# A change to a kernel

A Trainium2 kernel in Tile for eight cores. Each change is traced through the code before it is run; then its result is given, and at the end why.

## The inputs

From the reference program:

~~~python
D_MODEL = 1024
BATCH = 1
SEQ = 512
DEPTH = 2
N_HEADS = 16
HEAD_DIM = D_MODEL // N_HEADS
D_FF = ((8 * D_MODEL // 3 + 127) // 128) * 128
CONV_WIDTH = 3
CHUNK = 64
Q_BLOCK = 128
N_A_LAYERS = DEPTH // 2
N_B_LAYERS = DEPTH - N_A_LAYERS
RMS_EPS = 1e-6
FORGET_BIAS = 3.0
kernel_name = "yoco_stickbreak_fox_convffn"
_drawn_inputs = setup_float32
def setup_float32(seed: int = 0) -> dict:
    key = jax.random.key(0)
    ks = jax.random.split(key, 20)
    D, F, H = D_MODEL, D_FF, N_HEADS
    def w(k, shape, fan_in):
        return jax.random.normal(k, shape, jnp.float32) * fan_in ** -0.5
    def gain(k, shape):
        return 1.0 + 0.1 * jax.random.normal(k, shape, jnp.float32)
    return {
        "x": jax.random.normal(ks[0], (BATCH, SEQ, D), jnp.float32),
        "sb_pre_g": gain(ks[1], (N_A_LAYERS, D)),
        "sb_w_qkv": w(ks[2], (N_A_LAYERS, D, 3 * D), D),
        "sb_w_o": w(ks[3], (N_A_LAYERS, D, D), D),
        "sb_post_g": gain(ks[4], (N_A_LAYERS, D)),
        "kv_norm_g": gain(ks[5], (D,)),
        "w_kvf": w(ks[6], (D, 2 * D + H), D),
        "b_f": FORGET_BIAS + 0.5 * jax.random.normal(ks[7], (H,), jnp.float32),
        "fox_pre_g": gain(ks[8], (N_B_LAYERS, D)),
        "fox_w_q": w(ks[9], (N_B_LAYERS, D, D), D),
        "fox_w_o": w(ks[10], (N_B_LAYERS, D, D), D),
        "fox_post_g": gain(ks[11], (N_B_LAYERS, D)),
        "ffn_pre_g": gain(ks[12], (DEPTH, D)),
        "w_up": w(ks[13], (DEPTH, D, 2 * F), D),
        "conv_w": w(ks[14], (DEPTH, CONV_WIDTH, 2 * F), CONV_WIDTH),
        "conv_b": 0.02 * jax.random.normal(ks[15], (DEPTH, 2 * F), jnp.float32),
        "w_down": w(ks[16], (DEPTH, F, D), F),
        "ffn_post_g": gain(ks[17], (DEPTH, D)),
    }
def setup_float32(seed=0):
    import zlib
    import numpy as np
    out = dict(_drawn_inputs(seed))
    spreads = {}
    factors = {}
    for name, (base, spread) in spreads.items():
        noise = np.random.default_rng([zlib.crc32(name.encode()), seed]).standard_normal(out[name].shape)
        drawn = base * np.exp(spread * noise) if base else spread * noise
        out[name] = __import__('jax').numpy.asarray(drawn.astype(out[name].dtype))
    for name, factor in factors.items():
        out[name] = (out[name] * factor).astype(out[name].dtype)
    return out
def setup_inputs():
    return {k: jnp.asarray(v).astype(jnp.bfloat16) for k, v in setup_float32(0).items()}
~~~

## The kernel

This version passes the check below.

~~~python
from concourse import bass, mybir
BF = mybir.dt.bfloat16
F16 = mybir.dt.float16
F32 = mybir.dt.float32
AF = mybir.ActivationFunctionType
OP = mybir.AluOpType
AX = mybir.AxisListType
D, S, H, HD, F, KD = 1024, 512, 16, 64, 2816, 8
FC = F // 8
EPS = 1e-6
NEG = -1e30
GROUPS = [list(range(8))]
NCH = 2
T = S // NCH
TC = T // 8
MT = [(0, 128), (128, 128), (256, 96)]
I32 = mybir.dt.int32
LNEXP = "natural_log_exp_and_others"
def input_shard_spec():
    return {}
def pack_blocks(c):
    t0, t1 = c * T, (c + 1) * T
    segs = []
    for j in range(t1 // 128):
        lo = max(j * 128, t0)
        segs.append((j, lo - t0, t1 - lo))
    banks = []
    for j, lo, w in segs:
        for b in banks:
            if sum(x[2] for x in b) + w <= 512:
                b.append((j, lo, w))
                break
        else:
            banks.append([(j, lo, w)])
    return banks
def kernel(tc, ins, outs):
    nc = tc.nc
    out = outs[0]
    PE, ACT, DVE, POOL, SP = nc.tensor, nc.scalar, nc.vector, nc.gpsimd, nc.sync
    mm = PE.matmul
    NB = T // 128
    import contextlib
    st = contextlib.ExitStack()
    with st:
        sb = st.enter_context(tc.sbuf_pool(name="sb", bufs=1))
        wk = st.enter_context(tc.sbuf_pool(name="wk", bufs=2))
        psp = st.enter_context(tc.psum_pool(name="psp", bufs=6))
        psx = st.enter_context(tc.psum_pool(name="psx", bufs=2))
        def ps(dt=F32):
            return psp.tile([128, 512 if dt == F32 else 1024], dt, name="ps", tag="ps")
        def aux(dt=F32):
            return psx.tile([128, 512 if dt == F32 else 1024], dt, name="aux", tag="aux")
        def many(name, shape):
            return [sb.tile(shape, BF, name=f"{name}{c}") for c in range(NCH)]
        r_o = [many(f"ro{l}", [128, 8, TC]) for l in range(2)]
        r_x = [many(f"rx{l}", [128, 8, KD, TC]) for l in range(3)]
        r_y = [[many(f"ry{l}{q}", [128, 8, 4 * TC]) for q in range(2)] for l in range(2)]
        r_f = many("rf", [128, 8, D * TC // 128])
        shared = [t[:] for grp in r_o for t in grp]
        shared += [t[:] for a in r_x for t in a]
        shared += [t[:] for a in r_y for b in a for t in b]
        shared += [t[:] for t in r_f]
        cc = st.enter_context(
            tc.collective(replica_groups=GROUPS, shared_outs=shared, sems=len(shared))
        )
        sem_iter = iter(cc.sems)
        def allgather(dst, src):
            s = next(sem_iter)
            cc.remote_dma_broadcast_einops(dst, src, remote_sem=s, repeat="R p f -> S p R f")
            cc.wait_inc(s, 16, acquire=[dst])
        def alltoall(dst, src):
            s = next(sem_iter)
            cc.remote_dma_broadcast_einops(dst, src, remote_sem=s, rearrange="R p S f -> S p R f")
            cc.wait_inc(s, 16, acquire=[dst])
        x = ins["x"]
        xt = [None] * 4
        def load_x(i):
            t = wk.tile([128, D], BF, name=f"xt{i}", tag="k2", bufs=4)
            SP.dma_start(out=t[:], in_=x[0, i * 128:(i + 1) * 128, :])
            xt[i] = t
        def g2(name):
            a = ins[name]
            a = a[:] if len(a.shape) == 1 else a[:, :]
            return a.flatten().rearrange("(k c) -> k c", c=128)
        for i in range(4):
            load_x(i)
        prm0 = sb.tile([8, 128], BF, name="prm0")
        prm = sb.tile([128, 128], BF, name="prm")
        DVE.memset(prm[:], 0.0)
        ACT.dma_start(out=prm0[:], in_=g2("sb_pre_g"))
        pid = SP.partition_id()
        w_qkv = sb.tile([128, KD, 3, 128], BF, name="w_qkv", tag="wq")
        for i in range(3):
            SP.dma_start(out=w_qkv[:, :, i, :],
                         in_=ins["sb_w_qkv"][0, :, bass.ds(pid * 128 + i * D, 128)].rearrange("(k p) f -> p k f", p=128))
        zero = sb.tile([128, 512], BF, name="zero")
        DVE.memset(zero[:], 0.0)
        def warm(n, w=512):
            p = ps()
            for _ in range(n):
                mm(p[:, 0:w], zero[:, 0:128], zero[:, 0:w], start=True, stop=True)
        eps = sb.tile([128, 1], F32, name="eps")
        POOL.memset(eps[:], EPS)
        def const(name, dt, fill, op, other, pattern=-1):
            t = sb.tile([128, 128], dt, name=name)
            POOL.memset(t[:], other)
            if op is not None:
                POOL.affine_select(out=t[:], in_=t[:], compare_op=op, fill=fill, base=0,
                                   pattern=[[pattern, 128]], channel_multiplier=-pattern)
            return t
        ident = const("ident", BF, 1.0, OP.not_equal, 0.0)
        onef = const("onef", F32, None, None, 1.0)
        msb = const("msb", BF, NEG, OP.is_gt, 0.0, 1)
        ntri = const("ntri", F16, 0.0, OP.is_ge, -1.0)
        nones = const("nones", F16, None, None, -1.0)
        ones = const("ones", BF, None, None, 1.0 / D)
        one1 = const("one1", BF, None, None, 1.0)
        mfx = const("mfx", BF, NEG, OP.is_ge, 0.0)
        mfxt = const("mfxt", BF, NEG, OP.is_ge, 0.0, 1)
        tri = const("tri", F32, 0.0, OP.is_ge, 1.0, 1)
        def after(inst, prev, cls=mybir.DependencyClass.NoSync):
            tc.add_manual_dep(inst.ins, prev.ins.name,
                              mybir.DependencyInfo(cls, mybir.DependencyReason.DATA), reason="order")
        class Table:
            load, users = None, []
        def table(name):
            t = ACT.preload_act_table_set(name)
            for u in Table.users + ([Table.load] if Table.load else []):
                after(t, u)
            Table.load, Table.users = t, []
        def act(*a, **k):
            i = ACT.activation(*a, **k)
            after(i, Table.load)
            Table.users.append(i)
            return i
        table("softplus")
        pending = []
        def gate(inst, n=1):
            for _ in range(n):
                if pending:
                    d = pending.pop(0)()
                    if inst is not None:
                        after(d, inst, mybir.DependencyClass.Sync)
        row = 8
        for name in ("sb_post_g", "kv_norm_g", "fox_pre_g", "fox_post_g", "ffn_pre_g", "ffn_post_g"):
            a = g2(name)
            n = a.shape[0]
            SP.dma_start(out=prm[row:row + n, :], in_=a)
            row += n
        assert row == 72
        xo = []
        for c in range(NCH):
            t = sb.tile([TC, D], BF, name=f"xo{c}")
            SP.dma_start(out=t[:], in_=x[0, bass.ds(pid * TC + c * T, TC), :])
            xo.append(t)
        def w_load(name, dst, src):
            pending.append(lambda: SP.dma_start(out=dst, in_=src))
        def load_o(name):
            t = sb.tile([128, KD, D], BF, name="t_" + name, tag="wo")
            for h in range(4):
                w_load(name, t[:, 2 * h:2 * h + 2, :],
                       ins[name][0, h * 256:(h + 1) * 256, :].rearrange("(k p) f -> p k f", p=128))
            return t
        def load_up(l):
            t = sb.tile([128, KD, 2, FC], BF, name=f"w_up{l}")
            for h in range(2):
                for g in range(2):
                    w_load("up", t[:, 4 * h:4 * h + 4, g, :],
                           ins["w_up"][l, h * 512:(h + 1) * 512, bass.ds(pid * FC + g * F, FC)].rearrange(
                               "(k p) f -> p k f", p=128))
            return t
        def load_dn(l):
            t = sb.tile([128, 3, D], BF, name=f"w_dn{l}")
            w = ins["w_down"][l]
            w_load("dn", t[:, 0:2, :], w[bass.ds(pid * FC, 256), :].rearrange("(m p) f -> p m f", m=2))
            w_load("dn", t[0:96, 2, :], w[bass.ds(pid * FC + 256, 96), :])
            return t
        w_o0 = load_o("sb_w_o")
        gate(None, 4)
        cw = ins["conv_w"][:, :, :].rearrange("l t (g f) -> (l t g) f", g=2)
        SP.dma_start(out=prm[72:96, :], in_=cw[:, bass.ds(pid * FC, 256)].rearrange("a (m c) -> a m c", m=2))
        SP.dma_start(out=prm[96:108, 0:96], in_=cw[:, bass.ds(pid * FC + 256, 96)])
        cb = ins["conv_b"][:, :].rearrange("l (g f) -> (l g) f", g=2)
        SP.dma_start(out=prm[108:116, :], in_=cb[:, bass.ds(pid * FC, 256)].rearrange("a (m c) -> a m c", m=2))
        SP.dma_start(out=prm[116:120, 0:96], in_=cb[:, bass.ds(pid * FC + 256, 96)])
        bfb = sb.tile([128, 2], BF, name="bfb")
        SP.dma_start(out=bfb[:], in_=ins["b_f"][bass.ds(pid * 2, 2)].partition_broadcast(128))
        w_up0 = load_up(0)
        gate(None, 4)
        w_dn0 = load_dn(0)
        w_kv = sb.tile([128, KD, 386], BF, name="w_kv", tag="wq")
        for dst, name, off in ((128, "w_kvf", D), (258, "fox_w_q", 0), (0, "w_kvf", 0)):
            a = ins[name] if name == "w_kvf" else ins[name][0]
            w_load("kv", w_kv[:, :, dst:dst + 128],
                   a[:, bass.ds(pid * 128 + off, 128)].rearrange("(k p) f -> p k f", p=128))
        w_load("kv", w_kv[:, :, 256:258],
               ins["w_kvf"][:, bass.ds(pid * 2 + 2 * D, 2)].rearrange("(k p) f -> p k f", p=128))
        w_o1 = load_o("fox_w_o")
        w_up1 = load_up(1)
        w_dn1 = load_dn(1)
        par = sb.tile([128, 128], F32, name="par")
        gpre = sb.tile([128, 8], F32, name="gpre")
        def load_gpre():
            pp = aux(BF)
            PE.transpose(pp[:, 0:8], prm0[:], ident[0:8, 0:8])
            DVE.tensor_copy(gpre[:], pp[:, 0:8])
        def fold_qk(k):
            DVE.tensor_scalar(w_qkv[:, k, 0:2], w_qkv[:, k, 0:2], gpre[:, k:k + 1], None, OP.mult)
        def fold_v():
            for k in range(KD):
                POOL.tensor_scalar(w_qkv[:, k, 2], w_qkv[:, k, 2], gpre[:, k:k + 1], None, OP.mult)
        taps = [sb.tile([128, 3, 2, 3, 128], BF, name=f"taps{l}") for l in range(2)]
        def load_taps(l, eng, prev):
            for m in range(3):
                n = MT[m][1]
                for g in range(2):
                    for t in range(3):
                        after(eng.tensor_scalar(taps[l][0:n, m, g, t, :], ident[0:n, :], tap(l, t, g, m), None, OP.mult),
                              prev)
        def load_par():
            pp = aux(BF)
            PE.transpose(pp[:, 0:128], prm[:], ident[:])
            DVE.tensor_copy(par[:], pp[:, 0:128])
        def gain(r):
            return par[:, r:r + 8].unsqueeze(2).to_broadcast([128, 8, TC])
        def tap(l, t, g, m):
            r = 72 + ((l * 3 + t) * 2 + g) * 2 + m if m < 2 else 96 + (l * 3 + t) * 2 + g
            return par[0:MT[m][1], r:r + 1]
        def cbias(l, g, m):
            r = 108 + (l * 2 + g) * 2 + m if m < 2 else 116 + l * 2 + g
            return par[0:MT[m][1], r:r + 1]
        kv_folds = []
        def fold_kv(n, prev):
            for i in range(len(kv_folds), min(len(kv_folds) + n, 2 * KD)):
                k = i // 2
                lo, hi, row = (0, 258, 16) if i % 2 == 0 else (258, 386, 24)
                d = DVE.tensor_scalar(w_kv[:, k, lo:hi], w_kv[:, k, lo:hi], par[:, row + k:row + k + 1], None, OP.mult)
                after(d, prev)
                kv_folds.append(d)
        def newton_rsqrt(v, n, tg):
            w = wk.tile([128, 4, n], F32, name="nw" + tg)
            y, a = w[:, 0, :], w[:, 1, :]
            DVE.tensor_scalar(y.bitcast(I32), v.bitcast(I32), -0.5, 1597463007.0, OP.mult, OP.add)
            for it in range(2):
                DVE.scalar_tensor_tensor(a, y, -0.5, y, OP.mult, OP.mult)
                DVE.tensor_tensor(a, a, v, OP.mult)
                y2 = w[:, 2 + it, :]
                DVE.scalar_tensor_tensor(y2, a, 1.5, y, OP.add, OP.mult)
                y = y2
            return y
        aT = [sb.tile([128, KD, T], BF, name=f"aT{c}") for c in range(NCH)]
        xs = sb.tile([128, 4], F32, name="xs")
        rbc = sb.tile([128, S], F32, name="rbc")
        def x_sq(i):
            junk = wk.tile([128, D], BF, name="junk", tag="jk")
            if i % 2 == 0:
                ACT.activation(junk[:], xt[i][:], AF.Square, accum_out=xs[:, i:i + 1])
            else:
                DVE.scalar_tensor_tensor(junk[:], xt[i][:], 1.0, xt[i][:], OP.mult, OP.mult,
                                         accum_out=xs[:, i:i + 1])
        def x_tr(i):
            p = ps(BF)
            for k in range(KD):
                PE.transpose(p[:, k * 128:(k + 1) * 128], xt[i][:, k * 128:(k + 1) * 128], ident[:])
            return p
        def x_cp(i, p):
            c, b = i // NB, i % NB
            pv = p[:].rearrange("p (k t) -> p k t", k=KD)
            if i == 0:
                DVE.tensor_copy(aT[c][:, :, b * 128:(b + 1) * 128], pv)
            else:
                ACT.copy(aT[c][:, :, b * 128:(b + 1) * 128], pv)
        def x_newton():
            DVE.tensor_scalar(xs[:], xs[:], 1.0 / D, EPS, OP.mult, OP.add)
            return newton_rsqrt(xs[:], 4, "x")
        def x_bc(c, r):
            p = aux()
            for b in range(NB):
                i = c * NB + b
                dgf = wk.tile([128, 128], F32, name="dgf")
                if c == 0:
                    ACT.mul(dgf[:], ident[:], r[:, i:i + 1])
                else:
                    DVE.tensor_scalar(dgf[:], ident[:], r[:, i:i + 1], None, OP.mult)
                mm(p[:, b * 128:(b + 1) * 128], onef[:], dgf[:], start=True, stop=True)
            ACT.copy(rbc[:, c * T:(c + 1) * T], p[:, 0:T])
        hT = []
        def init_h():
            for c in range(NCH):
                p = aux(BF)
                for k in range(KD):
                    PE.transpose(p[:, k * TC:(k + 1) * TC], xo[c][:, k * 128:(k + 1) * 128], ident[0:TC, 0:TC])
                h = sb.tile([128, KD, TC], F32, name=f"h{c}")
                i = DVE.tensor_copy(h[:], p[:, 0:KD * TC].rearrange("p (k t) -> p k t", k=KD))
                hT.append(h)
            return i
        def proj(name, c, w_of, rhs_of, out_of):
            p = ps()
            for k in range(KD):
                mm(p[:, 0:T], w_of(k), rhs_of(c, k), start=k == 0, stop=k == KD - 1)
            t = sb.tile([128, T], BF, name=f"{name}{c}")
            out_of(t[:], p[:, 0:T])
            return t
        def rhs_a(c, k):
            return aT[c][:, k, :]
        def scaled(c, s):
            def f(o, p):
                DVE.scalar_tensor_tensor(o, p, s, rbc[:, c * T:(c + 1) * T], OP.mult, OP.mult)
            return f
        def v_proj(c, lhs_of, w_of, n, p):
            for b in range(NB):
                for k in range(KD):
                    for lo, hi, lhs in lhs_of(c, b):
                        mm(p[lo:hi, b * n:(b + 1) * n], lhs(k), w_of(k), start=k == 0, stop=k == KD - 1,
                           skip_group_check=True)
            return p
        def sb_scores(c, qT, kT):
            banks = pack_blocks(c)
            where = {}
            z, L = {}, {}
            for bi in reversed(range(len(banks))):
                for h in range(2):
                    hp = slice(h * 64, h * 64 + 64)
                    p = ps()
                    o = 0
                    for (j, lo, w) in banks[bi]:
                        where[j] = (bi, o, lo, w)
                        kc, kj = (j * 128) // T, (j * 128) % T
                        mm(p[:, o:o + w], kT[kc][hp, kj:kj + 128], qT[c][hp, lo:lo + w],
                           start=o == 0, stop=True, skip_group_check=True)
                        if j * 128 >= c * T:
                            mm(p[:, o:o + 128], ident[:], msb[:], start=False, stop=True, skip_group_check=True)
                        o += w
                    lt = wk.tile([128, 512], F16, name=f"L{c}{h}{bi}", bufs=1)
                    act(lt[:, 0:o], p[:, 0:o], AF.Softplus)
                    z[h, bi], L[h, bi] = p, lt
            return banks, where, z, L
        def sb_weights(c, state):
            banks, where, z, L = state
            W = {}
            for bi in reversed(range(len(banks))):
                for h in range(2):
                    p = z[h, bi]
                    o_all = sum(s[2] for s in banks[bi])
                    for (j, lo, w) in banks[bi]:
                        _, o, _, _ = where[j]
                        mm(p[:, o:o + w], ntri[:], L[h, bi][:, o:o + w], start=False, stop=True, skip_group_check=True)
                        for j2, (b2, o2, lo2, w2) in where.items():
                            if j2 > j:
                                mm(p[:, o + lo2 - lo:o + lo2 - lo + w2], nones[:], L[h, b2][:, o2:o2 + w2],
                                   start=False, stop=True, skip_group_check=True)
                    wt = wk.tile([128, 512], BF, name=f"W{c}{h}{bi}", tag="w1", bufs=8)
                    act(wt[:, 0:o_all], p[:, 0:o_all], AF.Exp)
                    W[h, bi] = wt
            return where, W
        def sb_values(c, state, vT):
            where, W = state
            po = aux()
            js = sorted(where)
            for j in js:
                for h in range(2):
                    hp = slice(h * 64, h * 64 + 64)
                    bi, o, lo, w = where[j]
                    vc, vj = (j * 128) // T, j % NB
                    mm(po[hp, lo:lo + w], vT[vc][:, vj, hp], W[h, bi][:, o:o + w],
                       start=j == 0, stop=j == js[-1], skip_group_check=True)
            o_sb = wk.tile([128, T], BF, name="o_sb")
            i = DVE.tensor_copy(o_sb[:], po[:, 0:T])
            return o_sb, i
        FB = sb.tile([128, 2, S], F32, name="FB")
        Fcol = sb.tile([128, S // 128, 2], F32, name="Fcol")
        def forget(c, pv):
            f = wk.tile([128, NB, 2], F32, name="f")
            DVE.tensor_tensor(f[:], pv[:, 0:NB * 130].rearrange("p (b f) -> p b f", f=130)[:, :, 128:130],
                              bfb[:].unsqueeze(1).to_broadcast([128, NB, 2]), OP.add)
            e = wk.tile([128, NB, 2], F32, name="e")
            ACT.activation(e[:], f[:], AF.Abs)
            act(e[:], e[:], AF.Exp, scale=-1.0)
            act(e[:], e[:], AF.Ln, bias=1.0)
            nl = wk.tile([128, NB, 2], F32, name="nl")
            DVE.scalar_tensor_tensor(nl[:], f[:], 0.0, e[:], OP.min, OP.subtract)
            p = ps()
            for b in range(NB):
                for h in range(2):
                    t = wk.tile([128, 128], F32, name="trn", bufs=4)
                    DVE.tensor_scalar(t[:], tri[:], nl[:, b, h:h + 1], -1.0, OP.mult, OP.mult)
                    mm(p[:, (b * 2 + h) * 128:(b * 2 + h + 1) * 128], onef[:], t[:], start=True, stop=True)
            pc = ps()
            DVE.tensor_scalar(nl[:], nl[:], -1.0, None, OP.mult)
            for b in range(NB):
                mm(pc[:, b * 2:b * 2 + 2], tri[:], nl[:, b, :], start=True, stop=True)
            for b in range(NB):
                j = c * NB + b
                pb = p[:, b * 256:(b + 1) * 256].rearrange("p (h t) -> p h t", h=2)
                o = FB[:, :, j * 128:(j + 1) * 128]
                if j == 0:
                    DVE.tensor_copy(o, pb)
                    DVE.tensor_copy(Fcol[:, j, :], pc[:, b * 2:b * 2 + 2])
                else:
                    carry = FB[:, :, j * 128 - 1:j * 128]
                    DVE.tensor_tensor(o, pb, carry.to_broadcast([128, 2, 128]), OP.add)
                    DVE.tensor_tensor(Fcol[:, j, :], pc[:, b * 2:b * 2 + 2], FB[:, :, j * 128 - 1], OP.add)
        def fox(c, qT, kT, vT, mid=lambda: None):
            mx = wk.tile([128, 2, NB], F32, name="mx")
            dgs = {}
            for h in range(2):
                hp = slice(h * 64, h * 64 + 64)
                for b in range(NB):
                    w = (c * NB + b + 1) * 128
                    p = ps()
                    for kc in range(c + 1):
                        n = min(T, w - kc * T)
                        mm(p[:, kc * T:kc * T + n], qT[c][hp, b * 128:(b + 1) * 128], kT[kc][hp, 0:n],
                           start=kc == 0, stop=True, skip_group_check=True)
                    mm(p[:, w - 128:w], ident[:], mfx[:], start=False, stop=True, skip_group_check=True)
                    lg = wk.tile([128, 512], F32, name="lg", tag="jk")
                    DVE.tensor_tensor_reduce(lg[:, 0:w], p[:, 0:w], FB[:, h, 0:w], 1.0, -3e38, OP.add, OP.max,
                                             mx[:, h, b:b + 1])
                    dg = wk.tile([128, 128], BF, name="dg", bufs=4)
                    DVE.tensor_scalar(dg[:], ident[:], mx[:, h, b:b + 1], -1.0, OP.mult, OP.mult)
                    dgs[h, b] = dg
            filled = mid()
            zs = {}
            banks = pack_blocks(c)
            for h in range(2):
                hp = slice(h * 64, h * 64 + 64)
                for bi, bank in enumerate(banks):
                    p = zs[h, bi] = ps()
                    o = 0
                    for (j, lo, w) in bank:
                        kc, kj = (j * 128) // T, (j * 128) % T
                        mm(p[:, o:o + w], kT[kc][hp, kj:kj + 128], qT[c][hp, lo:lo + w],
                           start=o == 0, stop=True, skip_group_check=True)
                        if j * 128 >= c * T:
                            mm(p[:, o:o + 128], ident[:], mfxt[:], start=False, stop=True, skip_group_check=True)
                        o += w
            return banks, zs, dgs, filled
        def fox_add(c, state, h):
            banks, zs, dgs, _ = state
            for bi, bank in enumerate(banks):
                p = zs[h, bi]
                o = 0
                for (j, lo, w) in bank:
                    for b in range(lo // 128, NB):
                        oo = o + b * 128 - lo
                        mm(p[:, oo:oo + 128], one1[:], dgs[h, b][:], start=False, stop=True,
                           skip_group_check=True)
                    o += w
            W = {}
            for bi, bank in enumerate(banks):
                o = 0
                for (j, lo, w) in bank:
                    wt = wk.tile([128, 512], BF, name="Wf", tag="w1", bufs=8)
                    act(wt[:, lo:T], zs[h, bi][:, o:o + w], AF.Exp, bias=Fcol[:, j, h:h + 1])
                    W[j] = (wt, lo)
                    o += w
            return W
        def fox_pv(c, W, h, vT, po, sm):
            n_s = (c + 1) * NB
            hp = slice(h * 64, h * 64 + 64)
            for j, (wt, lo) in W.items():
                vc, vj = (j * 128) // T, j % NB
                mm(po[hp, lo:T], vT[vc][:, vj, hp], wt[:, lo:T], start=j == 0, stop=j == n_s - 1,
                   skip_group_check=True)
                mm(sm[hp, lo:T], one1[:, 0:64], wt[:, lo:T], start=j == 0, stop=j == n_s - 1,
                   skip_group_check=True)
        def fox_end(po, sm):
            rc = wk.tile([128, 2, T], F32, name="rc", bufs=1)
            act(rc[:, 0, :], sm[:, 0:T], AF.Ln)
            act(rc[:, 1, :], rc[:, 0, :], AF.Exp, scale=-1.0)
            o_sb = wk.tile([128, T], BF, name="o_sb")
            i = DVE.tensor_tensor(o_sb[:], po[:, 0:T], rc[:, 1, :], OP.mult)
            return o_sb, i
        def sumsq(src3, tagp):
            sq = wk.tile([128, KD, TC], BF, name="sq" + tagp)
            i = ACT.activation(sq[:], src3, AF.Square)
            p = aux()
            for k in range(KD):
                mm(p[:, 0:TC], ones[:], sq[:, k, :], start=k == 0, stop=k == KD - 1)
            return p, i
        def rstd(p, tagp, ln):
            v = wk.tile([128, TC], F32, name="v" + tagp)
            if ln:
                act(v[:], p[:, 0:TC], AF.Ln, bias=eps[:])
                y = wk.tile([128, TC], F32, name="e" + tagp)
                act(y[:], v[:], AF.Exp, scale=-0.5)
                y = y[:]
            else:
                DVE.tensor_scalar(v[:], p[:, 0:TC], EPS, None, OP.add)
                y = newton_rsqrt(v[:], TC, tagp)
            return y.unsqueeze(1).to_broadcast([128, KD, TC])
        class Close:
            def __init__(self, c, y):
                self.c = c
                self.y3 = y[:, 0:KD * TC].rearrange("p (k t) -> p k t", k=KD)
            def ss(self):
                self.p, self.first = sumsq(self.y3, "y")
            def add(self, post_row, ln, last=False):
                c = self.c
                yg = wk.tile([128, KD, TC], F32, name="yg")
                DVE.tensor_tensor(yg[:], self.y3, gain(post_row), OP.mult)
                r = rstd(self.p, "y", ln)
                DVE.tensor_tensor(yg[:], yg[:], r, OP.mult)
                if last:
                    hb = wk.tile([128, KD, TC], BF, name="hb")
                    DVE.tensor_tensor(hb[:], hT[c][:], yg[:], OP.add)
                    return hb
                DVE.tensor_tensor(hT[c][:], hT[c][:], yg[:], OP.add)
                self.p, _ = sumsq(hT[c][:], "h")
            def send(self, l, pre_row, ln):
                c = self.c
                hg = hT[c]
                if pre_row is not None:
                    hg = wk.tile([128, KD, TC], F32, name="hg")
                    DVE.tensor_tensor(hg[:], hT[c][:], gain(pre_row), OP.mult)
                r = rstd(self.p, "h", ln)
                a = wk.tile([128, KD, TC], BF, name="a")
                i = DVE.tensor_tensor(a[:], hg[:], r, OP.mult)
                allgather(r_x[l][c][:].rearrange("p r k t -> p r (k t)"), a[:].rearrange("p k t -> p (k t)"))
                return i
        def rhs_x(l):
            return lambda c, k: r_x[l][c][:, :, k, :]
        def lhs_x(l):
            n = 128 // TC
            return lambda c, b: [(r * TC, (r + 1) * TC, lambda k, r=r: r_x[l][c][:, b * n + r, k, :])
                                 for r in range(n)]
        def send_o(l, c, o_sb):
            alltoall(r_o[l][c][:], o_sb[:].rearrange("p (s t) -> p s t", s=8))
        def out_proj(l, c, w_o):
            y = aux()
            for d in range(KD):
                for k in range(KD):
                    mm(y[:, d * TC:(d + 1) * TC], w_o[:, k, d * 128:(d + 1) * 128], r_o[l][c][:, k, :],
                       start=k == 0, stop=k == KD - 1)
            return y
        hs = [sb.tile([128, 2, 2 + S], BF, name=f"hs{m}") for m in range(3)]
        for m in range(3):
            DVE.memset(hs[m][:, :, 0:2], 0.0)
        class Ffn:
            def __init__(self, l, c, rx, w_up, w_dn):
                self.l, self.c, self.rx, self.w_up, self.w_dn = l, c, rx, w_up, w_dn
                self.sg = []
            def up(self, m, gs=(0, 1)):
                c = self.c
                off, n = MT[m]
                if gs[0] == 0:
                    self.pu = ps()
                p = self.pu
                lo = 2 + c * T
                for g in gs:
                    for k in range(KD):
                        mm(p[0:n, g * T:(g + 1) * T], self.w_up[:, k, g, off:off + n], self.rx(c, k),
                           start=k == 0, stop=k == KD - 1, skip_group_check=True)
                if gs[-1] == 1:
                    ACT.copy(hs[m][0:n, 0, lo:lo + T], p[0:n, 0:T])
                    DVE.tensor_copy(hs[m][0:n, 1, lo:lo + T], p[0:n, T:2 * T])
            def conv(self, m):
                l, c = self.l, self.c
                n = MT[m][1]
                p = ps()
                for g in range(2):
                    for t in range(3):
                        mm(p[0:n, g * T:(g + 1) * T], taps[l][0:n, m, g, t, 0:n],
                           hs[m][0:n, g, c * T + t:c * T + t + T], start=t == 0, stop=t == 2, skip_group_check=True)
                G = wk.tile([128, T], BF, name="G")
                act(G[0:n, :], p[0:n, 0:T], AF.Gelu_apprx_tanh, bias=cbias(l, 0, m))
                s_g = wk.tile([128, T], BF, name="s_g", bufs=6)
                self.last = DVE.scalar_tensor_tensor(s_g[0:n, :], p[0:n, T:2 * T], cbias(l, 1, m), G[0:n, :], OP.add, OP.mult)
                self.sg.append(s_g)
            def down(self, q):
                yp = wk.tile([128, 8, 4, TC], BF, name="yp", tag="k2", bufs=4)
                pp = [ps(), ps()]
                def part(d2, ms):
                    for dd in range(2):
                        d = q * 4 + d2 * 2 + dd
                        for m in ms:
                            n = MT[m][1]
                            mm(pp[d2][:, dd * T:(dd + 1) * T], self.w_dn[0:n, m, d * 128:(d + 1) * 128],
                               self.sg[m][0:n, :], start=m == 0 and dd == 0, stop=m == 2, skip_group_check=True)
                part(0, (0, 1))
                part(1, (0, 1))
                for d2 in range(2):
                    part(d2, (2,))
                    src = pp[d2][:, 0:2 * T].rearrange("p (d s t) -> p s d t", d=2, s=8)
                    dst = yp[:, :, d2 * 2:d2 * 2 + 2, :]
                    if d2 == 0:
                        ACT.copy(dst, src)
                    else:
                        self.last = DVE.tensor_copy(dst, src)
                alltoall(r_y[self.l][q][self.c][:], yp[:].rearrange("p s d t -> p s (d t)"))
            def vsum(self):
                y = wk.tile([128, KD * TC], F32, name="ysum", bufs=1)
                H = 4 * TC
                for q in range(2):
                    a = r_y[self.l][q][self.c]
                    t = wk.tile([128, 4, H], F32, name="ytree", bufs=1)
                    DVE.tensor_tensor(t[:], a[:, 0:4, :], a[:, 4:8, :], OP.add)
                    DVE.tensor_tensor(t[:, 0:2, :], t[:, 0:2, :], t[:, 2:4, :], OP.add)
                    DVE.tensor_tensor(y[:, q * H:(q + 1) * H], t[:, 0, :], t[:, 1, :], OP.add)
                return y
            def sum(self):
                y = aux()
                for q in range(2):
                    for r in range(8):
                        mm(y[:, q * 4 * TC:(q + 1) * 4 * TC], ident[:], r_y[self.l][q][self.c][:, r, :],
                           start=r == 0, stop=r == 7, skip_group_check=True)
                return y
        def finish(c, hb, hold=None):
            G2 = 128 // TC
            W = D // G2
            p = ps(BF)
            for k in range(KD):
                g, kk = k // (KD // G2), k % (KD // G2)
                PE.transpose(p[g * TC:(g + 1) * TC, kk * 128:(kk + 1) * 128], hb[:, k, :], ident[:])
            o = wk.tile([128, W], BF, name="o_fin")
            DVE.tensor_copy(o[:], p[:, 0:W])
            allgather(r_f[c][:], o[:])
            for g in range(G2):
                d = SP.dma_start(
                    out=out[0, c * T:(c + 1) * T, g * W:(g + 1) * W].rearrange("(r t) f -> t r f", r=8),
                    in_=r_f[c][g * TC:(g + 1) * TC, :, :])
                if hold is not None:
                    after(d, hold, mybir.DependencyClass.Sync)
        A, B = range(2)
        EPE, EACT, EDVE = mybir.EngineType.PE, mybir.EngineType.Activation, mybir.EngineType.DVE
        qT, kT, vT, state = [], [], [], []
        with tc.manual_schedule(engines={EPE, EDVE, EACT}):
            warm(3)
            load_gpre()
            tr = [x_tr(i) for i in range(4)]
            warm(7)
            x_sq(0)
            x_sq(1)
            x_sq(2)
            x_cp(0, tr[0])
            x_cp(1, tr[1])
            x_sq(3)
            x_cp(3, tr[3])
            x_cp(2, tr[2])
            r0 = x_newton()
            x_bc(A, r0)
            for k in range(KD):
                fold_qk(k)
            fold_v()
        ctx = contextlib.ExitStack()
        ctx.enter_context(tc.manual_schedule(engines={EPE}))
        for c in (A, B):
            qT.append(proj("q0", c, lambda k: w_qkv[:, k, 0, :], rhs_a, scaled(c, HD ** -0.5)))
            kT.append(proj("k0", c, lambda k: w_qkv[:, k, 1, :], rhs_a, scaled(c, 1.0)))
            if c == A:
                x_bc(B, r0)
            state.append(sb_scores(c, qT, kT))
        def l0_v(c):
            p = v_proj(c, lambda c, b: [(0, 128, lambda k: aT[c][:, k, b * 128:(b + 1) * 128])],
                       lambda k: w_qkv[:, k, 2, :], 128, aux())
            t = sb.tile([128, NB, 128], BF, name=f"v0{c}")
            for b in range(NB):
                j = c * NB + b
                DVE.tensor_scalar(t[:, b, :], p[:, b * 128:(b + 1) * 128], r0[:, j:j + 1], None, OP.mult)
            vT.append(t)
        l0_v(A)
        table(LNEXP)
        wA = sb_weights(A, state[A])
        l0_v(B)
        o_sb, i = sb_values(A, wA, vT)
        send_o(0, A, o_sb)
        wB = sb_weights(B, state[B])
        load_par()
        load_taps(0, DVE, init_h())
        o_sb, i = sb_values(B, wB, vT)
        send_o(0, B, o_sb)
        ca = Close(A, out_proj(0, A, w_o0))
        gate(i, 2)
        ca.ss()
        cb = Close(B, out_proj(0, B, w_o0))
        ca.add(8, True)
        cb.ss()
        warm(3)
        ca.send(0, 40, True)
        cb.add(8, True)
        warm(1)
        i = cb.send(0, 40, True)
        gate(i, 8)
        table("gelu_apprx_tanh_and_others")
        fa, fb = [Ffn(0, c, rhs_x(0), w_up0, w_dn0) for c in (A, B)]
        fa.up(0)
        fa.up(1)
        fa.conv(0)
        fa.up(2)
        fa.conv(1)
        fold_kv(3, fa.last)
        fb.up(0, (0,))
        fa.conv(2)
        fold_kv(4, fa.last)
        fa.down(0)
        fold_kv(4, fa.last)
        fa.down(1)
        fold_kv(5, fa.last)
        fb.up(0, (1,))
        fb.up(1)
        ca = Close(A, fa.vsum())
        fb.conv(0)
        fb.up(2, (0,))
        ca.ss()
        fb.up(2, (1,))
        fb.conv(1)
        ca.add(56, False)
        fb.conv(2)
        ca.send(1, None, False)
        fb.down(0)
        fb.down(1)
        table(LNEXP)
        qT, kT, vT, fx = [], [], [], []
        def l1_v(c):
            p = v_proj(c, lhs_x(1), lambda k: w_kv[:, k, 128:258], 130, ps())
            t = sb.tile([128, NB, 128], BF, name=f"v1{c}")
            vT.append(t)
            return p
        def l1_q(c):
            qT.append(proj("q1", c, lambda k: w_kv[:, k, 258:386], rhs_x(1), lambda o, p: ACT.mul(o, p, HD ** -0.5)))
        def l1_k(c):
            kT.append(proj("k1", c, lambda k: w_kv[:, k, 0:128], rhs_x(1), lambda o, p: ACT.copy(o, p)))
        def l1_f(c, p):
            forget(c, p)
            DVE.tensor_copy(vT[c][:], p[:, 0:NB * 130].rearrange("p (b f) -> p b f", f=130)[:, :, 0:128])
        p = l1_v(A)
        l1_q(A)
        l1_k(A)
        cb = Close(B, fb.sum())
        l1_f(A, p)
        cb.ss()
        cb.add(56, True)
        gate(cb.send(1, None, True), 2)
        fx.append(fox(A, qT, kT, vT))
        W = [fox_add(A, fx[A], h) for h in range(2)]
        warm(2)
        po, sm = aux(), aux()
        for h in range(2):
            fox_pv(A, W[h], h, vT, po, sm)
        o_sb, i = fox_end(po, sm)
        send_o(1, A, o_sb)
        load_taps(1, POOL, i)
        p = l1_v(B)
        l1_q(B)
        l1_k(B)
        l1_f(B, p)
        fx.append(fox(B, qT, kT, vT, lambda: out_proj(1, A, w_o1)))
        ca = Close(A, fx[B][3])
        ca.ss()
        gate(ca.first, 6)
        W = [fox_add(B, fx[B], h) for h in range(2)]
        ca.add(32, True)
        po, sm = aux(), aux()
        fox_pv(B, W[0], 0, vT, po, sm)
        fox_pv(B, W[1], 1, vT, po, sm)
        o_sb, i = fox_end(po, sm)
        send_o(1, B, o_sb)
        ca.send(2, 48, True)
        fa, fb = [Ffn(1, c, rhs_x(2), w_up1, w_dn1) for c in (A, B)]
        fa.up(0)
        cb = Close(B, out_proj(1, B, w_o1))
        fa.up(1, (0,))
        cb.ss()
        fa.up(1, (1,))
        cb.add(32, True)
        fa.up(2)
        cb.send(2, 48, True)
        table("gelu_apprx_tanh_and_others")
        fa.conv(0)
        fa.conv(1)
        fa.conv(2)
        fa.down(0)
        fa.down(1)
        fb.up(0)
        fb.up(1)
        fb.conv(0)
        fb.up(2)
        fb.conv(1)
        ca = Close(A, fa.vsum())
        ca.ss()
        ra = ca.add(64, False, last=True)
        fb.conv(2)
        finish(A, ra)
        fb.down(0)
        fb.down(1)
        table(LNEXP)
        cb = Close(B, fb.sum())
        cb.ss()
        finish(B, cb.add(64, True, last=True))
        ctx.close()
~~~

## The check

Each version is built for the chip and then run in the instruction-level simulator with its race detector on. The run must end, and the outputs must be finite and agree with the reference within bounds. A version can fail by a data race, a semaphore race, a deadlock, NaN or inf, wrong values, a read of memory that it has not written, or a refusal by the build. The simulator fills memory that was never written with NaN and refuses most reads of bytes that still belong to an earlier tile. Tile gives a tile its slot at its first write; tiles of one tag take their slots in the order in which the code first writes them, while other ready work may be reordered; a deadlock over slots is found when the kernel is built.

## Change 1, to the kernel above

~~~diff
--- before.py
+++ after.py
@@ -175,14 +175,14 @@
             w_load("dn", t[:, 0:2, :], w[bass.ds(pid * FC, 256), :].rearrange("(m p) f -> p m f", m=2))
             w_load("dn", t[0:96, 2, :], w[bass.ds(pid * FC + 256, 96), :])
             return t
-        w_o0 = load_o("sb_w_o")
-        gate(None, 4)
         cw = ins["conv_w"][:, :, :].rearrange("l t (g f) -> (l t g) f", g=2)
         SP.dma_start(out=prm[72:96, :], in_=cw[:, bass.ds(pid * FC, 256)].rearrange("a (m c) -> a m c", m=2))
         SP.dma_start(out=prm[96:108, 0:96], in_=cw[:, bass.ds(pid * FC + 256, 96)])
         cb = ins["conv_b"][:, :].rearrange("l (g f) -> (l g) f", g=2)
         SP.dma_start(out=prm[108:116, :], in_=cb[:, bass.ds(pid * FC, 256)].rearrange("a (m c) -> a m c", m=2))
         SP.dma_start(out=prm[116:120, 0:96], in_=cb[:, bass.ds(pid * FC + 256, 96)])
+        w_o0 = load_o("sb_w_o")
+        gate(None, 4)
         bfb = sb.tile([128, 2], BF, name="bfb")
         SP.dma_start(out=bfb[:], in_=ins["b_f"][bass.ds(pid * 2, 2)].partition_broadcast(128))
         w_up0 = load_up(0)
@@ -220,7 +220,7 @@
         def load_par():
             pp = aux(BF)
             PE.transpose(pp[:, 0:128], prm[:], ident[:])
-            DVE.tensor_copy(par[:], pp[:, 0:128])
+            return DVE.tensor_copy(par[:], pp[:, 0:128])
         def gain(r):
             return par[:, r:r + 8].unsqueeze(2).to_broadcast([128, 8, TC])
         def tap(l, t, g, m):
@@ -471,13 +471,14 @@
             o_sb = wk.tile([128, T], BF, name="o_sb")
             i = DVE.tensor_tensor(o_sb[:], po[:, 0:T], rc[:, 1, :], OP.mult)
             return o_sb, i
-        def sumsq(src3, tagp):
+        def square(src3, tagp):
             sq = wk.tile([128, KD, TC], BF, name="sq" + tagp)
-            i = ACT.activation(sq[:], src3, AF.Square)
+            return sq, ACT.activation(sq[:], src3, AF.Square)
+        def sumsq(sq):
             p = aux()
             for k in range(KD):
                 mm(p[:, 0:TC], ones[:], sq[:, k, :], start=k == 0, stop=k == KD - 1)
-            return p, i
+            return p
         def rstd(p, tagp, ln):
             v = wk.tile([128, TC], F32, name="v" + tagp)
             if ln:
@@ -493,8 +494,9 @@
             def __init__(self, c, y):
                 self.c = c
                 self.y3 = y[:, 0:KD * TC].rearrange("p (k t) -> p k t", k=KD)
+                self.sq, self.first = square(self.y3, "y")
             def ss(self):
-                self.p, self.first = sumsq(self.y3, "y")
+                self.p = sumsq(self.sq)
             def add(self, post_row, ln, last=False):
                 c = self.c
                 yg = wk.tile([128, KD, TC], F32, name="yg")
@@ -506,7 +508,7 @@
                     DVE.tensor_tensor(hb[:], hT[c][:], yg[:], OP.add)
                     return hb
                 DVE.tensor_tensor(hT[c][:], hT[c][:], yg[:], OP.add)
-                self.p, _ = sumsq(hT[c][:], "h")
+                self.sq, _ = square(hT[c][:], "h")
             def send(self, l, pre_row, ln):
                 c = self.c
                 hg = hT[c]
@@ -644,12 +646,6 @@
             fold_v()
         ctx = contextlib.ExitStack()
         ctx.enter_context(tc.manual_schedule(engines={EPE}))
-        for c in (A, B):
-            qT.append(proj("q0", c, lambda k: w_qkv[:, k, 0, :], rhs_a, scaled(c, HD ** -0.5)))
-            kT.append(proj("k0", c, lambda k: w_qkv[:, k, 1, :], rhs_a, scaled(c, 1.0)))
-            if c == A:
-                x_bc(B, r0)
-            state.append(sb_scores(c, qT, kT))
         def l0_v(c):
             p = v_proj(c, lambda c, b: [(0, 128, lambda k: aT[c][:, k, b * 128:(b + 1) * 128])],
                        lambda k: w_qkv[:, k, 2, :], 128, aux())
@@ -658,27 +654,37 @@
                 j = c * NB + b
                 DVE.tensor_scalar(t[:, b, :], p[:, b * 128:(b + 1) * 128], r0[:, j:j + 1], None, OP.mult)
             vT.append(t)
+        for c in (A, B):
+            qT.append(proj("q0", c, lambda k: w_qkv[:, k, 0, :], rhs_a, scaled(c, HD ** -0.5)))
+            kT.append(proj("k0", c, lambda k: w_qkv[:, k, 1, :], rhs_a, scaled(c, 1.0)))
+            if c == A:
+                x_bc(B, r0)
+            state.append(sb_scores(c, qT, kT))
         l0_v(A)
+        i = load_par()
         table(LNEXP)
         wA = sb_weights(A, state[A])
         l0_v(B)
+        load_taps(0, DVE, i)
         o_sb, i = sb_values(A, wA, vT)
         send_o(0, A, o_sb)
         wB = sb_weights(B, state[B])
-        load_par()
-        load_taps(0, DVE, init_h())
+        init_h()
         o_sb, i = sb_values(B, wB, vT)
         send_o(0, B, o_sb)
         ca = Close(A, out_proj(0, A, w_o0))
         gate(i, 2)
         ca.ss()
+        ca.add(8, True)
+        warm(3)
         cb = Close(B, out_proj(0, B, w_o0))
-        ca.add(8, True)
         cb.ss()
-        warm(3)
+        ca.ss()
         ca.send(0, 40, True)
         cb.add(8, True)
-        warm(1)
+        warm(4)
+        cb.ss()
+        warm(2)
         i = cb.send(0, 40, True)
         gate(i, 8)
         table("gelu_apprx_tanh_and_others")
@@ -698,14 +704,14 @@
         fold_kv(5, fa.last)
         fb.up(0, (1,))
         fb.up(1)
-        ca = Close(A, fa.vsum())
+        ca = Close(A, fa.sum())
         fb.conv(0)
-        fb.up(2, (0,))
         ca.ss()
-        fb.up(2, (1,))
+        ca.add(56, False)
+        fb.up(2)
         fb.conv(1)
-        ca.add(56, False)
         fb.conv(2)
+        ca.ss()
         ca.send(1, None, False)
         fb.down(0)
         fb.down(1)
@@ -730,11 +736,13 @@
         l1_f(A, p)
         cb.ss()
         cb.add(56, True)
-        gate(cb.send(1, None, True), 2)
-        fx.append(fox(A, qT, kT, vT))
+        def mid():
+            cb.ss()
+            gate(cb.send(1, None, True), 2)
+        fx.append(fox(A, qT, kT, vT, mid))
         W = [fox_add(A, fx[A], h) for h in range(2)]
         warm(2)
-        po, sm = aux(), aux()
+        po, sm = ps(), ps()
         for h in range(2):
             fox_pv(A, W[h], h, vT, po, sm)
         o_sb, i = fox_end(po, sm)
@@ -746,24 +754,27 @@
         l1_f(B, p)
         fx.append(fox(B, qT, kT, vT, lambda: out_proj(1, A, w_o1)))
         ca = Close(A, fx[B][3])
+        gate(ca.first, 6)
         ca.ss()
-        gate(ca.first, 6)
+        ca.add(32, True)
         W = [fox_add(B, fx[B], h) for h in range(2)]
-        ca.add(32, True)
-        po, sm = aux(), aux()
+        po, sm = ps(), ps()
         fox_pv(B, W[0], 0, vT, po, sm)
+        ca.ss()
+        ca.send(2, 48, True)
         fox_pv(B, W[1], 1, vT, po, sm)
         o_sb, i = fox_end(po, sm)
         send_o(1, B, o_sb)
-        ca.send(2, 48, True)
         fa, fb = [Ffn(1, c, rhs_x(2), w_up1, w_dn1) for c in (A, B)]
+        warm(4)
         fa.up(0)
         cb = Close(B, out_proj(1, B, w_o1))
         fa.up(1, (0,))
         cb.ss()
+        cb.add(32, True)
         fa.up(1, (1,))
-        cb.add(32, True)
         fa.up(2)
+        cb.ss()
         cb.send(2, 48, True)
         table("gelu_apprx_tanh_and_others")
         fa.conv(0)
@@ -777,11 +788,11 @@
         fb.up(2)
         fb.conv(1)
         ca = Close(A, fa.vsum())
+        fb.conv(2)
         ca.ss()
         ra = ca.add(64, False, last=True)
-        fb.conv(2)
+        fb.down(0)
         finish(A, ra)
-        fb.down(0)
         fb.down(1)
         table(LNEXP)
         cb = Close(B, fb.sum())
~~~

### Trace

**1. Hunks in order.**
- The `prm` DMAs for rows 72–119 go before `load_o("sb_w_o")` and `gate(None, 4)`.
- `load_par` returns its DVE copy.
- `sumsq` becomes `square` (ACT, tile `sqy`/`sqh`) and `sumsq(sq)` (PE, tag `aux`). `Close.__init__` squares, and `add` now only squares.
- The q/k/score loop moves below `def l0_v`; `load_par` and `load_taps(0)` move up.
- The layer 0 closing sequence is re-sequenced, with more `warm` calls.
- FFN 0: `fa.sum()` (PSUM) replaces `fa.vsum()`.
- Layer 1 A: `cb.ss`/`cb.send` move into a `mid` callback; `po, sm` become `ps()`.
- Layer 1 B: same tag change, and `ca.ss`/`ca.send(2)` go between the two `fox_pv`.
- End: `fb.conv(2)` and `fb.down(0)` are hoisted.

**2. Pending list.** Is `pending` popped differently? `load_o` still adds 4 and `gate(None, 4)` removes them before `load_up(0)` adds its 4. After that: dn0 2, kv 4, o1 4, up1 4, dn1 2, making 16. The gates take 2, 8, 2, then 6 (4 left). Each weight is loaded before use: kv and o1 by the gate of 8, up1 and dn1 by `gate(ca.first, 6)`. That last gate reads `first`, which `__init__` now sets, so the move ahead of `ca.ss()` finds the name.

**3. Does every `p` exist before `rstd` reads it?** `add` leaves only `self.sq`, so a second `ss()` must precede every `send`.
- Layer 0 A: Close, ss, add, ss, send. Layer 0 B: the same.
- FFN 0 A: `ss`, `add(56, False)`, `ss`, `send(1, ...)`. B: `ss`, `add`, then `mid` runs `ss` and `send`.
- Layer 1 A: ss, add, ss (after `fox_pv(B, W[0]...)`), send. B: ss, add, ss, send.
- Last FFN: ss, `add(last=True)`, which returns before the square.

A missing second `ss` would have reused the y sum silently; none is missing. `sqy` and `sqh` have two slots each, and a third writer needs only an earlier `ss` in PE order.

**4. `par` moved up.** `load_par` transposes all of `prm` on PE. Its bytes come from `DVE.memset(prm[:], 0.0)` and the SP DMAs, all coded earlier, and none waits on PE. `load_taps(0, DVE, i)` follows with `i` the copy, a valid `prev` for `after`. `i` is then overwritten by `o_sb, i = sb_values(...)`, so `gate(i, 2)` still gets the value from B. `init_h()` still precedes `ca.add`, the first use of `hT`.

**5. `ps` in the score phase.** Chunk A packs 256+128=384 into one bank, ×2 heads = 2 tiles. Chunk B packs 512 and 384, ×2 = 4. All 6 `ps` slots are held, so any `ps()` before `sb_weights(A)` would hang PE. `l0_v` and `load_par` use `aux()`; the inserted block adds no `ps`. Their `aux` readers are DVE copies or multiplies that need no later PE work.

**6. `aux` in layer 0.** Two slots; PE is in manual order.
- y_A takes one, `ca.ss` the other. `ca.add` frees both through `yg` on DVE and `rstd` on ACT.
- y_B takes one, `cb.ss` the other.
- The second `ca.ss()` is a fifth tile. Its slot comes from y_B or p_B, whose readers are in `cb.add`, written after `ca.send`.

Is that a cycle? The reader `DVE.tensor_tensor(yg[:], self.y3, gain(post_row), OP.mult)` needs y_B, `par` and the second `yg` slot; the Ln needs p_B and `eps`. Neither needs `ca.ss` or `ca.send`. Only PE is manual in this region: `tc.manual_schedule(engines={EPE})`. Ready DVE and ACT work may therefore run ahead of the code order, and a slot is freed. First writes of tag `yg` stay A then B; `vh`, `hg` and `a` also stay A then B. The later `cb.ss()` needs `sqh` from `cb.add`, whose reads free the slots of both y_B and p_B, and the second `ca.ss()` holds only one of them.

**7. FFN 0 `fa.sum()`.** Matmuls of `ident` on `r_y[...][:, r, :]`, 128 columns per q, 256 in all, in one 2 KiB bank. For q=1, `start` clears the bank's bits, but q=0 has already finished its eight terms. The Trainium skill's PSUM page says clearing touches bits and not data, so columns 0–127 survive. Column order q*128+(d,t) equals that of `vsum`. `yg` then has a single PSUM input beside `par` in SBUF, legal for DVE. PE waits for A's two exchanges, sent after `fa.down`, before this point. `ss` and the second `ss` follow with slots freed by DVE alone.

**8. Layer 1 A.** `fox` calls `mid()` once, after the maxima; the returned None is stored in an unused field. `cb.ss` there needs `sqh` from `cb.add`, whose `p` comes from the earlier `cb.ss`. Then `zs` holds 2 `ps`, `warm(2)` 1, `po`, `sm` 2: five of six. `l1_v(B)` reads `r_x[1][B]`, sent in `mid`, earlier in PE order. The `po`/`sm` readers are ACT and DVE in `fox_end`, so the next `ps` users get slots.

Each `po` half starts at j=0 with lo=0 and covers 256 columns in its own two quadrants, so head 1 does not clear head 0's bits.

**9. Layer 1 B, the tight place.** `zs` is 4 banks, `po` and `sm` 2 more: exactly 6, and no `warm` lies between. Earlier `ps` tiles have readers on ACT/DVE only; `zs` is freed by the Exps of `fox_add`. Tiles of tag `w1`: 4 blocks × 2 heads = 8 = `bufs`; A's four were freed by A's `fox_pv`.

`aux`: y, first p, then the second `ca.ss` needs one of them back; `ca.add` is already written and needs no further PE work. Does `fa.up(0)` wait on something behind it? `r_x[2][A]` depends on `ca.send(2)`, whose matmuls lie between the two `fox_pv`. `warm(4)` opens one `ps` with no reader, freed at its end.

**10. Tables, semaphores, the end.** `ca.add(32, True)` and both `send(2, ...)` stay under LNEXP; layer 1 `cb.send(2)` precedes the gelu `table`. Collectives still number 4+6+8+2=20, one semaphore each, in the same order on every core. `send_o(1, B)` and `ca.send(2)` merely trade places, as do `finish(A)` and `fb.down(0)`. `fb.down(0)` needs three `s_g` tiles, all written because `fb.conv(2)` now precedes it. `finish(A)` uses one `ps` after down's two.

**11. Weighing.** No fault was followed to a failure. The riskiest access is the third live `aux` tile in layer 0, closed by the `yg` and Ln readers that need no later PE instruction. Next is the full six-bank use in layer 1 B, closed by the Exps written before `po`. The forecast is a pass, with remaining doubt on slot deadlock.

Verdict before the run: it passes the check (chance of passing: 88 in 100).

### Result

The version passed the check.

## Why change 1 passed

A near version deadlocked:

~~~text
concourse.bass_interp.DeadlockException: Deadlock detected!
Tile aux_1704 (needed by I-1705, InstMatmult from kernel.py::480) is waiting for a slot of tag 'aux' (without tag= or offset=, a tile's tag is its name) of pool 'psx' (bufs=2); all of that tag's slots are held by aux_1694, aux_1695.
If the tiles on a line above must be live at the same time, raise bufs= for their tag or give some of them another tag.
Core 0, ins I-1706, InstMatmult from kernel.py::480 deadlocked waiting for instruction I-1705, InstMatmult from kernel.py::480 to start in instruction I-1706
[cut]
~~~

From that version to this one:

~~~diff
--- before.py
+++ after.py
@@ -743,5 +743,5 @@
         W = [fox_add(A, fx[A], h) for h in range(2)]
         warm(2)
-        po, sm = aux(), aux()
+        po, sm = ps(), ps()
         for h in range(2):
             fox_pv(A, W[h], h, vT, po, sm)
@@ -759,5 +759,5 @@
         ca.add(32, True)
         W = [fox_add(B, fx[B], h) for h in range(2)]
-        po, sm = aux(), aux()
+        po, sm = ps(), ps()
         fox_pv(B, W[0], 0, vT, po, sm)
         ca.ss()
~~~

The place most easily broken is layer 1, chunk B, where `ca.ss()` now stands between `fox_pv(B, W[0], 0, vT, po, sm)` and `fox_pv(B, W[1], 1, vT, po, sm)`. PE follows written order there (`manual_schedule(engines={EPE})`). `ca.ss()` takes an `aux` tile from a pool of two.

With `po, sm = aux(), aux()`, `po` and `sm` would hold both slots. They are freed only after `fox_end`, which needs the second `fox_pv`, queued on PE behind `ca.ss()`. The near version's message fits: a matmul needs a third `aux` tile while `aux_1694` and `aux_1695` hold all slots. Line 480 is the matmul in `sumsq`. The numbers identify the holders as `po` and `sm`: the two were made one after the other, and the eight numbers between `aux_1695` and `aux_1704` are the eight matmuls of `fox_pv(B, W[0], 0, vT, po, sm)`.

`po, sm = ps(), ps()` breaks the cycle. `ca.ss()` then competes only with y and the first p, whose readers are written before it. The `ps` tag fits: four `zs` banks plus two is `bufs=6`.

In the first kernel `po, sm = aux(), aux()` was safe because `sumsq(hT[c][:], "h")` ran inside `ca.add(32, True)`, ahead of `po`, and none came between the two `fox_pv`. Chunk A has no `ss()` between its calls, so its retagging is not what avoids this deadlock; alone it was not run. The rule comes from the code and the message: a tile waits until a slot of its tag is released.

On a chip. No chip run of this version is shown, and a pass in the simulator leaves that open.

The trace in hindsight. The deciding step is 9: `po` and `sm` take the last two of six `ps` banks, and `aux` holds only y and the first p. It never says what the old tag would have done.

Step 2, "up1 and dn1 by `gate(ca.first, 6)`": two of up1's four loads leave at the earlier `gate(..., 2)`; the last gate pops the other two and dn1's two. Step 7, "slots freed by DVE alone": y is also read by the ACT Square in `__init__`; only p there is freed by DVE alone. Step 6 likewise leaves out the Square in `__init__` as a reader of y_B. Step 9, "`ca.send(2)`, whose matmuls": `send` issues no matmul; the ones between the two `fox_pv` are those of the second `ca.ss()`. None of these slips changes a conclusion.

Step 11 ranks layer 0 riskiest; the near version locked up at layer 1 B's tag. The pass settles the doubt on slot deadlock. No step rested on left-out lines.

To carry over. When a PE block that takes a PSUM tile is moved between two halves of an accumulation under manual PE order, count the slots of its tag held by the open accumulators, and check that another slot of that tag is free or has a release that needs no matmul queued behind the block.
